# Two modulated transformer layers with latent and windowed attention and product-key experts

A Trainium2 kernel in Tile, and a series of changes to it. Each change is traced through the code, then its result is given.

For each of two layers the kernel projects queries, keys and values, runs latent attention and windowed attention per 128-token tile, applies the output projection, and lets `route` and `choose` pick sixteen experts per head. Tiles named in `DENSE` have their choices turned into one-hot gate tables and go through `dense_experts`, which streams the whole expert table through TensorE. The other tiles go through `experts`: `u_rows` gathers one table row per token for each of 128 choices and `dot` reduces it on VectorE, then `v_rows` gathers rows and accumulates them on VectorE, or on ScalarE with GpSimd. Gathered rows share the "gv" tag, and `behind` adds an edge that keeps the use of a row after the gather issued `LAG` steps later. Tile supplies semaphores and slots, and the dense part, with the remaining gathers spread through it, runs under `manual_schedule` with `free[0]` False.

## The inputs

The reference program's inputs, by name, type and shape:

~~~text
x: float32 [1, 512, 1024]
c: float32 [1, 1024]
ctx: float32 [1, 256, 1024]
c_ctx: float32 [1024]
ada_w: float32 [2, 1024, 6144]
ada_b: float32 [2, 6144]
norm1_g: float32 [2, 1024]
norm2_g: float32 [2, 1024]
w_in: float32 [2, 1024, 1440]
mla_qa_g: float32 [2, 384]
mla_wuq: float32 [2, 384, 768]
mla_kva_g: float32 [2, 256]
mla_wukv: float32 [2, 256, 1024]
mla_qn_g: float32 [2, 96]
mla_kn_g: float32 [2, 96]
swa_qn_g: float32 [2, 64]
swa_kn_g: float32 [2, 64]
swa_sink: float32 [2, 8]
w_out: float32 [2, 1024, 1024]
peer_wq: float32 [2, 1024, 2048]
peer_keys: float32 [2, 8, 2, 128, 128]
peer_u: float32 [2, 16384, 1024]
peer_v: float32 [2, 16384, 1024]
~~~

## The kernel

This version passes the check below. Parts that the changes do not touch are left out, as marked.

~~~python
import math
from contextlib import ExitStack
import numpy as np
import concourse.bass as bass
import concourse.tile as tile
from concourse import mybir
from concourse._compat import with_exitstack
import concourse._compat as _compat
def _warn_once_fixed(msg, *args, **kwargs):
    kwargs.pop("level", None)
_compat.warn_once_per_call_stack = _warn_once_fixed
_compat.log.warn_once_per_call_stack = _warn_once_fixed
try:
    bass.log.warn_once_per_call_stack = _warn_once_fixed
except Exception:
    pass
F32 = mybir.dt.float32
F32R = mybir.dt.float32r
BF = mybir.dt.bfloat16
I32 = mybir.dt.int32
U32 = mybir.dt.uint32
AF = mybir.ActivationFunctionType
OP = mybir.AluOpType
AX = mybir.AxisListType
D = 1024
S = 512
C = 256
L = 2
P = 128
KC = D // P
H = 8
NOPE, ROPE, QK, VD = 64, 32, 96, 64
QR, KVR = 384, 256
SD = 64
NK = 128
TK = 16
NE = NK * NK
EPS = 1e-6
BIG = 1e30
PEXP = 3
DENSE = ((0, 1, 2), (1, 2))
QB = 2
GT = 8
AR = 1
GC = 16
V16 = 2
O2B = 4
ONACT = 2
ET = mybir.EngineType
MANUAL = {ET.PE, ET.DVE, ET.Activation, ET.Pool, ET.SP}
SHARE = ((0, 1), (0, 0, 1))
LAG = 5
LATE = (8, 16)
SPILL = (40, 0)
AHEAD = (0.46, 0.48)
PARTS = ((0, 0), (0, 1), (1, 0))
COLS = {"qa": (0, 384), "sq": (384, 512), "kva": (896, 288), "sk": (1184, 256)}
PAIRS = [(a, b) for a in range(TK) for b in range(TK) if (a + 1) * (b + 1) <= TK]
NP_ = len(PAIRS)
ROW0 = [float(sum(TK // (b + 1) for b in range(a))) for a in range(TK)]
BLOCKS = []
_o = 0
for _a in range(TK):
    _w = TK // (_a + 1)
    if BLOCKS and BLOCKS[-1][3] == _w:
        BLOCKS[-1][2] += 1
    else:
        BLOCKS.append([_o, _a, 1, _w])
    _o += _w
@with_exitstack
def body(ctx: ExitStack, tc: tile.TileContext, I, out):
    nc = tc.nc
    cst = ctx.enter_context(tc.tile_pool(name="cst", bufs=1))
    wts = ctx.enter_context(tc.tile_pool(name="wts", bufs=4))
    gat = ctx.enter_context(tc.tile_pool(name="gat", bufs=5))
    exp = ctx.enter_context(tc.tile_pool(name="exp", bufs=1))
    psv = ctx.enter_context(tc.tile_pool(name="psv", bufs=1, space=bass.MemoryType.PSUM))
    att = tmp = rou = sm = psb = psm = None
    def mm():
        return psm.tile([P, 512], F32, tag="m0", name="m0")
    def m1():
        return psm.tile([P, 512], F32, tag="m1", name="m1", bufs=2)
    q_ps = m1
    sc_ps = mm
    def big():
        return psb.tile([P, 1024], F32, tag="big", name="big")
    def acc_ps():
        return psv.tile([P, 512], F32, tag="acc", name="acc")
    def gv_tile(n):
        return gat.tile([P, n], F32, tag="gv", name="gv", bufs=6)
    def tm(tag, shape, dt=F32, bufs=1):
        return tmp.tile(list(shape), dt, tag=tag, name=tag, bufs=bufs)
    def ex(tag, shape, dt=F32, bufs=1):
        return exp.tile(list(shape), dt, tag=tag, name=tag, bufs=bufs)
    io = cst.tile([P, P], F32, name="io")
    nc.gpsimd.iota(io, pattern=[[1, P]], base=0, channel_multiplier=0, allow_small_or_imprecise_dtypes=True)
    pi = cst.tile([P, 1], F32, name="pi")
    nc.gpsimd.iota(pi, pattern=[[1, 1]], base=0, channel_multiplier=1, allow_small_or_imprecise_dtypes=True)
    ident = cst.tile([P, P], F32, name="ident")
    nc.vector.tensor_scalar(ident, io, pi, None, op0=OP.is_equal)
    identb = cst.tile([P, P], BF, name="identb")
    nc.vector.tensor_copy(identb, ident)
    mlo = cst.tile([P, P], BF, name="mlo")
    nc.vector.tensor_scalar(mlo, io, pi, -BIG, op0=OP.is_lt, op1=OP.mult)
    mhi = cst.tile([P, P], BF, name="mhi")
    nc.vector.tensor_scalar(mhi, io, pi, -BIG, op0=OP.is_gt, op1=OP.mult)
    eps_t = cst.tile([P, 1], F32, name="eps_t")
    nc.vector.memset(eps_t, EPS)
    NT = {"lat": S // P, "ctx": C // P}
    hcur = {}
    for st, src in (("ctx", I["ctx"]), ("lat", I["x"])):
        for i in range(NT[st]):
            hcur[st, i] = src[i * P:(i + 1) * P, :]
    def h_store(st, i, t, dst=None, q=nc.sync):
        if dst is None:
            dst = tc.dram_tile([P, D], F32, name=f"h_{st}{i}")
        q.dma_start(dst, t)
        hcur[st, i] = dst
    def h_load(st, i, tag="hld", bufs=2, q=nc.sync):
        t = tm(tag, (P, D), bufs=bufs)
        q.dma_start(t, hcur[st, i])
        return t
    cT = cst.tile([P, KC, 2], F32, name="cT")
    nc.sync.dma_start(cT, I["cT"])
    sT = cst.tile([P, KC, 2], F32, name="sT")
    nc.scalar.activation(sT, cT, AF.Silu)
    J = {"lat": 0, "ctx": 1}
    def big_w(src, cn):
        ws = []
        for c in range(src.shape[0] // (2 * P)):
            w = wts.tile([P, 2, 512], F32, tag="w4", name="w4")
            nc.sync.dma_start(w[:, :, :cn], src[c * 2 * P:(c + 1) * 2 * P].rearrange("(k p) n -> p k n", p=P))
            ws += [w[:, j, :] for j in range(2)]
        return ws
    gates = {(l, i): tc.dram_tile([2, D], F32, name=f"gate{l}{i}") for l in range(L) for i in (2, 5)}
    def ada_w(l, r, k):
        ws = []
        for i in range(2):
            w = wts.tile([P, 2, 512], F32, tag="w4", name="adaw")
            nc.sync.dma_start(w.rearrange("p j n -> p (j n)"),
                              I["ada_w"][l][k * P:(k + 1) * P, (2 * r + i) * D:(2 * r + i + 1) * D])
            ws += [w[:, j, :] for j in range(2)]
        return ws
    def ada_w_early(after):
        def load(l, r, k):
            ws = []
            for i in range(2):
                w = gv_tile(2 * 512).rearrange("p (j n) -> p j n", j=2)
                if after is not None and (r, k, i) == (0, 0, 0):
                    nc.vector.tensor_copy(w[:, 0, 0:1], after)
                nc.gpsimd.dma_start(w.rearrange("p j n -> p (j n)"),
                                    I["ada_w"][l][k * P:(k + 1) * P, (2 * r + i) * D:(2 * r + i + 1) * D])
                ws += [w[:, j, :] for j in range(2)]
            return ws
        return load
    def ada(l, m, early=None):
        for r in range(3):
            load, ps_a, ps_t = (ada_w, mm, m1) if (l, r) == (0, 0) else (ada_w_early(early), acc_ps, acc_ps)
            ps = ps_a()
            for k in range(KC):
                w = load(l, r, k)
                for j in range(4):
                    nc.tensor.matmul(ps[32 * j:32 * j + 2, :], sT[:, k, :], w[j],
                                     start=(k == 0), stop=(k == KC - 1))
            rows = gv_tile(512)
            nc.gpsimd.dma_start(rows, I["ada_b"][l, r])
            for j in range(4):
                x = rows[32 * j:32 * j + 2, :]
                nc.vector.tensor_tensor(x, x, ps[32 * j:32 * j + 2, :], OP.add)
                i = 2 * r + j // 2
# ... lines 171 to 176 left out
            for i in (2 * r, 2 * r + 1):
                t = cst.tile([P, KC, 2], F32, tag=f"mod{i}", name=f"mod{i}", bufs=2)
                j = 2 * (i % 2)
                nc.vector.tensor_copy(t.rearrange("p (j c) v -> p j c v", j=2), pv[:, j:j + 2, :, 0:2])
                if i in (1, 4):
                    g = cst.tile([P, KC], F32, tag=f"ng{i}", name=f"ng{i}")
# ... lines 183 to 186 left out
            yield
    def gate_row(t, l, i, st, n, q=nc.gpsimd):
        q.dma_start(t, gates[l, i][J[st]:J[st] + 1, n * 512:n * 512 + t.shape[1]].to_broadcast(list(t.shape)))
        return t
    def rstd_of(ss, n):
        nc.scalar.activation(ss, ss, AF.Sqrt, bias=eps_t, scale=1.0 / n)
        nc.vector.reciprocal(ss, ss)
        return ss
    def rms_rows(src, n, junk=None):
        if junk is None:
            junk = tm("upd", (P, D), BF)
        ss = sm.tile([P, 1], F32, tag="ss", name="ss")
        nc.scalar.activation(junk[:, :n], src, AF.Square, accum_out=ss)
        return rstd_of(ss, n)
    def diag(r):
        d = sm.tile([P, P], F32, tag="diag", name="diag", bufs=2)
        nc.vector.tensor_scalar(d, ident, r, None, op0=OP.mult)
        return d
# ... lines 205 to 221 left out
    for t, w in (("m", ROPE), ("s", SD)):
        for f in ("cos_", "sin_"):
            trig[f + t] = cst.tile([P, S // P, w], F32, name=f + t)
            nc.sync.dma_start(trig[f + t], I[f + t])
    def layer_consts(l):
        k = {}
        n = 2 * QK + 2 * SD + H
        g = cst.tile([P, n], F32, tag="gains", name="gains")
# ... lines 230 to 234 left out
        cols = cst.tile([P, 9], F32, tag="gcols", name="gcols")
# ... lines 236 to 238 left out
        lat = cst.tile([P, 2], F32, tag="glat", name="glat")
# ... lines 240 to 260 left out
    def heads_ss(src, nh, w):
        sq = tm("pexp", (P, H * QK), bufs=PEXP)
        sqv = sq[:, :nh * w].rearrange("p (h w) -> p h w", w=w)
        nc.scalar.activation(sqv, src, AF.Square)
        ss = sm.tile([P, nh], F32, tag=f"hss{nh}", name="hss")
        nc.vector.reduce_sum(ss, sqv, axis=AX.X)
        return ss
    def low(ps, n):
        x = tm("lowr", (P, QR), bufs=2)
        dg = diag(rms_rows(ps[:, :n], n, x))
        nc.scalar.activation(x[:, :n], ps[:, :n], AF.Copy)
        return x, dg
# ... lines 273 to 286 left out
    def heads_T(q, dst, cols, gain):
        for b in range(2):
            pt = m1()
            for h in range(4):
                nc.tensor.transpose(pt[:QK, h * P:(h + 1) * P], q[:, b * 4 + h, :], ident)
            nc.scalar.activation(dst[:, b * 4:(b + 1) * 4, cols], pt[:QK, :].rearrange("p (h t) -> p h t", t=P),
                                 AF.Copy, scale=gain[:QK])
    def fm_tile(name):
        return att.tile([P, KC, P], F32, tag="aT", name=name, bufs=3)
    def proj(aT, w, cn):
        ps = mm()
        for k in range(KC):
            nc.tensor.matmul(ps[:, :cn], aT[:, k, :], w[k][:, :cn],
                             start=(k == 0), stop=(k == KC - 1))
        return ps
    def in_w(l, grp):
        c0, cn = COLS[grp]
        return big_w(I["w_in"][l][:, c0:c0 + cn], cn), cn
    def project_kv(l, st, tiles, aT, K, kv):
# ... lines 306 to 308 left out
        for j in range(len(tiles)):
            ps = proj(aT[j], w, cn)
            krs = sm.tile([P, 1, ROPE], F32, tag="krs", name="krs", bufs=2)
# ... lines 312 to 314 left out
        for j, i in enumerate(tiles):
# ... lines 316 to 320 left out
            s1 = sm.tile([P, 1], F32, tag="ss", name="ss")
            j2 = sm.tile([P, ROPE], F32, tag="j2", name="j2", bufs=2)
# ... lines 323 to 353 left out
    def project_q(l, st, tiles, aT, K, qs):
        qT = [att.tile([QK, H, P], F32, tag="qT", name="qT", bufs=2) for _ in tiles]
        sqT = [att.tile([P, H // 2, P], F32, tag="sqT", name="sqT", bufs=2) for _ in tiles]
# ... lines 357 to 359 left out
        for c in range(QR // P):
            t = wts.tile([P, H * QK], F32, tag="w4", name="wuq")
# ... lines 362 to 397 left out
    def soft(ps, n, scale, sink):
        m = sm.tile([P, 1], F32, tag="mx", name="mx")
        nc.vector.reduce_max(m, ps[:, :n], axis=AX.X)
        nb = sm.tile([P, 1], F32, tag="nb", name="nb")
        if sink is not None:
            nc.vector.tensor_scalar(m, m, scale, sink, op0=OP.mult, op1=OP.max)
            nc.vector.tensor_scalar(nb, m, -1.0, None, op0=OP.mult)
        else:
            nc.vector.tensor_scalar(nb, m, -scale, None, op0=OP.mult)
        e = tm("pexp", (P, H * QK), bufs=PEXP)
        su = sm.tile([P, 1], F32, tag="su", name="su")
        nc.scalar.activation(e[:, :n], ps[:, :n], AF.Exp, bias=nb, scale=scale, accum_out=su)
        if sink is not None:
            es = sm.tile([P, 1], F32, tag="es", name="es")
# ... lines 412 to 414 left out
        d = sm.tile([P, P], F32, tag="dsu", name="dsu", bufs=3)
        nc.scalar.activation(d, ident, AF.Copy, scale=su)
        return e, d
    def pair_pv(pe, n, vof, dst):
        nb = n // P
        po = mm()[:, :P]
        for b0 in range(0, nb, 2):
            bn = min(2, nb - b0)
            pt = m1()
            for b in range(bn):
                for x in range(2):
                    nc.tensor.matmul(pt[:, (2 * b + x) * P:(2 * b + x + 1) * P],
                                     pe[x][0][:, (b0 + b) * P:(b0 + b + 1) * P], pe[x][1], start=True, stop=True)
            eT = tm("peT", (P, 4, P), bufs=3)
            dv = eT[:, :2 * bn, :].rearrange("p b t -> p (b t)")
            nc.scalar.activation(dv, pt[:, :2 * bn * P], AF.Copy)
            for b in range(bn):
                for x in range(2):
                    nc.tensor.matmul(po[x * VD:(x + 1) * VD, :], vof(x, b0 + b), eT[:, 2 * b + x, :],
                                     start=(b0 + b == 0), stop=(b0 + b == nb - 1))
        nc.scalar.activation(dst, po, AF.Copy)
    def attend(l, st, i, qT, sqT, K, kv):
        nk = C if st == "ctx" else C + S
        oT = fm_tile("oT")
        for c in range(H // 2):
            yield
            pe = []
            for h in (2 * c, 2 * c + 1):
                ps = big()
                for k0 in range(0, nk, 512):
                    n = min(512, nk - k0)
                    nc.tensor.matmul(ps[:, k0:k0 + n], qT[:, h, :], kv["kT"][:, h, k0:k0 + n],
                                     start=True, stop=True)
                pe.append(soft(ps, nk, QK ** -0.5, None))
            pair_pv(pe, nk, lambda x, kt: kv["v"][:, kt, (2 * c + x) * VD:(2 * c + x + 1) * VD],
                    oT[:, c, :])
        j0, j1 = (0, 0) if st == "ctx" else (max(0, i - 1), min(NT[st], i + 2))
        nk2 = C + (j1 - j0) * P
        for c in range(H // 2):
# ... lines 454 to 456 left out
            for x in range(2):
                hp = x * SD
                q = sqT[hp:hp + SD, c, :]
                ps = big()
                nc.tensor.matmul(ps[:, :C], q, kv["skT"][hp:hp + SD, g, :C], start=True, stop=True)
                for j in range(j0, j1):
                    dst = ps[:, C + (j - j0) * P:C + (j - j0 + 1) * P]
                    nc.tensor.matmul(dst, q, kv["skT"][hp:hp + SD, g, C + j * P:C + (j + 1) * P],
                                     start=True, stop=(j == i))
                    if j != i:
                        nc.tensor.matmul(dst, identb, mlo if j < i else mhi, start=False, stop=True)
                pe.append(soft(ps, nk2, SD ** -0.5, K["sink"][:, 2 * c + x:2 * c + x + 1]))
            pair_pv(pe, nk2, lambda x, kt: kv["sv"][:, kt if kt < 2 else kt + j0, g * SD:(g + 1) * SD],
                    oT[:, 4 + c, :])
        return oT
    def out_proj(l, tiles, oT, m):
        pb = [big() for _ in tiles]
        for n in range(2):
            w = big_w(I["w_out"][l][:, n * 512:(n + 1) * 512], 512)
            for p, o in zip(pb, oT):
                for k in range(KC):
                    nc.tensor.matmul(p[:, n * 512:(n + 1) * 512], o[:, k, :], w[k], start=(k == 0), stop=(k == KC - 1))
            yield
        res = []
        for p, (st, i) in zip(pb, tiles):
            h = h_load(st, i)
            for n in range(2):
                cs = slice(n * 512, (n + 1) * 512)
                gb = gate_row(rou.tile([P, 512], F32, tag="gate", name="gate"), l, 2, st, n, nc.sync)
                u = tm("upd", (P, 512))
                nc.vector.tensor_tensor(u, p[:, cs], gb, OP.mult)
                nc.vector.tensor_tensor(h[:, cs], h[:, cs], u, OP.add)
            h_store(st, i, h)
            bT = fm_tile("bT")
            modulated_T(bT, h, m[4], m[3], J[st])
            yield
            if st == "lat" and i in DENSE[l]:
                bd = tc.dram_tile([P, KC, P], F32, name=f"bT_{i}")
                nc.sync.dma_start(bd, bT)
            else:
                bt = tm("hld", (P, D), bufs=2)
                for half in range(2):
                    ps = m1()
                    for c in range(4):
                        nc.tensor.transpose(ps[:, c * P:(c + 1) * P], bT[:, half * 4 + c, :], ident)
                    nc.scalar.activation(bt[:, half * 512:(half + 1) * 512], ps, AF.Copy)
                bd = tc.dram_tile([P, D], F32, name=f"b_{st}{i}")
                nc.sync.dma_start(bd, bt)
            res.append((bT, bd))
        return res
    def route(l, bTs):
        res = [(exp.tile([P, 16, TK], F32, tag="v16", name="v16", bufs=V16),
                exp.tile([P, 16, TK], U32, tag="i16", name="i16", bufs=V16)) for _ in bTs]
        n = len(bTs)
        z = 4 // n
        def best(hp, keys, q):
            ps = sc_ps()
            for x in range(z):
                for t in range(n):
                    c = slice((x * n + t) * P, (x * n + t + 1) * P)
                    nc.tensor.matmul(ps[:, c], q[:, c], keys[:, (hp + x) % 4, :], start=True, stop=True)
            for x in range(z):
                for t, (v16, i16) in enumerate(res):
                    s = ps[:, (x * n + t) * P:(x * n + t + 1) * P]
                    v, ix = v16[:, hp + x], i16[:, hp + x]
                    r = rou.tile([P, NK], F32, tag="mrep", name="mrep", bufs=1)
                    nc.vector.max(v[:, 0:8], s)
                    nc.vector.max_index(ix[:, 0:8], v[:, 0:8], s)
                    nc.vector.match_replace(r, v[:, 0:8], s, -3e38)
                    nc.vector.max(v[:, 8:16], r)
                    nc.vector.max_index(ix[:, 8:16], v[:, 8:16], r)
        pend = None
        for hp in range(0, 16, z):
            if hp % 4 == 0:
                keys = rou.tile([P, 4, NK], F32, tag="keys", name="keys", bufs=2)
                nc.sync.dma_start(keys, I["keysT"][l][:, hp:hp + 4, :])
            ps = q_ps()
            for x in range(z):
                yield
                w = wts.tile([P, KC, P], F32, tag="w4", name="wq")
                nc.sync.dma_start(w, I["wq"][l][hp + x])
                for t, bT in enumerate(bTs):
                    for k in range(KC):
                        c = slice((x * n + t) * P, (x * n + t + 1) * P)
                        nc.tensor.matmul(ps[:, c], w[:, k, :], bT[:, k, :], start=(k == 0), stop=(k == KC - 1))
            if pend:
                best(*pend)
            q = rou.tile([P, 512], F32, tag="pq", name="pq", bufs=1)
            nc.scalar.activation(q, ps, AF.Copy)
            pend = (hp, keys, q)
        best(*pend)
        return res
    def fold16(x):
        for n in (1, 2, 4, 8):
            y = x.rearrange("p (a z) k -> p a z k", z=2 * n)
            nc.vector.tensor_tensor(y[:, :, 0], y[:, :, 0], y[:, :, n], OP.add)
        return x[:, 0]
    def choose(v16, i16, dn):
        vv = v16.rearrange("p (h s) k -> p h s k", s=2)
        cand = exp.tile([P, H, NP_], F32, tag="cand", name="cand")
        for o, a, na, w in BLOCKS:
            for x in range(na if w > 1 else 1):
                if w > 1:
                    d_ = cand[:, :, o + x * w:o + (x + 1) * w]
                    x0 = vv[:, :, 0, a + x:a + x + 1].to_broadcast([P, H, w])
                    x1 = vv[:, :, 1, 0:w]
                else:
                    d_ = cand[:, :, o:o + na]
                    x0 = vv[:, :, 0, a:a + na]
                    x1 = vv[:, :, 1, 0:1].to_broadcast([P, H, na])
                nc.vector.tensor_tensor(d_, x0, x1, OP.add)
        cv = exp.tile([P, H, TK], F32, tag="cv", name="cv")
        ci = exp.tile([P, H, TK], U32, tag="ci", name="ci")
# ... lines 570 to 578 left out
        cb = exp.tile([P, TK, H], BF, tag="cb", name="cb")
        nc.vector.tensor_copy(cb, ci.rearrange("p h k -> p k h"))
        cb = cb.rearrange("p k h -> p (k h)")
        sb = exp.tile([P, 2, TK, H], BF, tag="sb", name="sb")
        nc.vector.tensor_copy(sb, i16.rearrange("p (h s) k -> p s k h", s=2))
        sd = exp.tile([P, 2, TK, H], BF, tag="sd", name="sd")
        nc.vector.tensor_copy(sd[:, :, 0], sb[:, :, 0])
        nc.vector.tensor_tensor(sd[:, :, 1:], sb[:, :, 1:], sb[:, :, :TK - 1], OP.subtract)
        m = exp.tile([P, TK, P], BF, tag="m16", name="m16")
        m4 = m.rearrange("p a (k h) -> p a k h", h=H)
        ij = exp.tile([P, 2, P], BF, tag="ij", name="ij")
        def look(x, steps, s_):
            for a in range(TK):
                nc.vector.tensor_scalar(m[:, a], x, steps[a], None, op0=OP.is_ge)
            nc.vector.tensor_tensor(m4, m4, sd[:, s_].unsqueeze(2).to_broadcast([P, TK, TK, H]), OP.mult)
            nc.vector.tensor_copy(ij[:, s_], fold16(m))
# ... lines 595 to 603 left out
        ef = exp.tile([P, P], F32, tag="ef" + dn, name="ef", bufs=2)
        nc.vector.scalar_tensor_tensor(ef, ij[:, 0], float(NK), ij[:, 1], op0=OP.mult, op1=OP.add)
        g = exp.tile([P, TK, H], F32, tag="g" + dn, name="g", bufs=2)
        ce = exp.tile([P, H, TK], F32, tag="ce", name="ce")
        nc.vector.tensor_tensor(ce, cv, cv[:, :, 0:1].to_broadcast([P, H, TK]), OP.subtract)
        nc.scalar.activation(ce, ce, AF.Exp)
        gs = exp.tile([P, H], F32, tag="gs", name="gs")
# ... lines 611 to 613 left out
        return ef, g.rearrange("p k h -> p (k h)")
    free = [True]
    def behind(ins, gather):
        if free[0]:
            tc.add_manual_dep(ins.ins, gather.ins.name,
                              mybir.DependencyInfo(mybir.DependencyClass.NoSync, mybir.DependencyReason.DATA), reason="lag")
    def u_rows(l, ef, g, bd):
        bt = gat.tile([P, D], F32, tag="btok", name="btok", bufs=1)
        nc.gpsimd.dma_start(bt, bd)
        idx = exp.tile([P, P], I32, tag="idx", name="idx", bufs=2)
        nc.vector.tensor_copy(idx, ef)
        a = exp.tile([P, P], F32, tag="a", name="a", bufs=2)
        got = []
        def dot(k, t):
            return nc.vector.tensor_tensor_reduce(out=t, in0=t, in1=bt, scale=1.0, scalar=0.0,
                                                  op0=OP.mult, op1=OP.add, accum_out=a[:, k:k + 1])
        for k in range(P):
            t = gat.tile([P, D], F32, tag="gv", name="u", bufs=6)
            ins = nc.gpsimd.indirect_dma_start(out=t, out_offset=None, in_=I[f"u{l}"],
                                               in_offset=bass.IndirectOffsetOnAxis(ap=idx[:, k:k + 1], axis=0))
            got.append((k, t))
            if len(got) > LAG:
                behind(dot(*got.pop(0)), ins)
            yield
        for x in got:
            dot(*x)
        nc.scalar.activation(a, a, AF.Gelu)
        nc.vector.tensor_tensor(a, a, g, OP.mult)
        return a
    def v_rows(l, st, i, ef, w, dst):
        if dst is None:
            dst = tc.dram_tile([P, D], F32, name=f"h_{st}{i}")
        idx = exp.tile([P, P], I32, tag="idx", name="idx", bufs=2)
        nc.vector.tensor_copy(idx, ef)
        accs = [gat.tile([P, D], F32, tag=f"vacc{x}", name="vacc", bufs=1) for x in range(2)]
        got, begun = [], set()
        def add(k, t):
            turns = SHARE[0 if free[0] else 1]
            x = turns[k % len(turns)]
            if k == P - 1 and len(begun) == 1:
# ... lines 654 to 658 left out
            elif x:
                ins = nc.scalar.activation(t, t, AF.Copy, scale=w[:, k:k + 1])
                nc.gpsimd.tensor_tensor(acc, acc, t, OP.add)
                return ins
            else:
                return nc.vector.scalar_tensor_tensor(acc, t, w[:, k:k + 1], acc, op0=OP.mult, op1=OP.add)
        for k in range(P):
            t = gv_tile(D)
            ins = nc.gpsimd.indirect_dma_start(out=t, out_offset=None, in_=I[f"v{l}"],
                                               in_offset=bass.IndirectOffsetOnAxis(ap=idx[:, k:k + 1], axis=0))
            got.append((k, t))
            if len(got) > LAG:
                behind(add(*got.pop(0)), ins)
            yield
# ... lines 673 to 678 left out
        h = gv_tile(D)
        nc.gpsimd.dma_start(h, hcur[st, i])
        nc.vector.tensor_tensor(h, h, acc, OP.add)
        nc.gpsimd.dma_start(dst, h)
        hcur[st, i] = dst
    def both(a, b):
        val = None
        live = [a, b]
        while live:
            for x in list(live):
                try:
                    next(x)
                    yield
                except StopIteration as e:
                    live.remove(x)
                    if x is a:
                        val = e.value
        return val
    def experts(jobs, together):
        prev = iter(())
        for n, (l, st, i, (ef, g), bd, dst) in enumerate(jobs):
            if n not in together:
                yield from prev
                prev = iter(())
            w = yield from both(u_rows(l, ef, g, bd), prev)
            prev = v_rows(l, st, i, ef, w, dst)
        yield from prev
    def one_hots(jobs, n, Gd):
# ... lines 707 to 710 left out
        ix = rou.tile([P, P], I32, tag="ix", name="ix")
        nc.vector.tensor_copy(ix, ps[:, :P])
        gT = rou.tile([P, P], F32, tag="gT", name="gT")
        nc.vector.tensor_copy(gT, ps[:, P:2 * P])
        ii = []
        for op, v in ((OP.logical_shift_right, 7), (OP.bitwise_and, NK - 1)):
            x = rou.tile([P, P], I32, tag="mrep", name="iy", bufs=1)
            nc.vector.tensor_scalar(x, ix, v, None, op0=op)
            y = rou.tile([P, P], F32, tag=f"i{v}", name="i12")
            nc.vector.tensor_copy(y, x)
            ii.append(y)
        i1, i2 = ii
        nT = rou.tile([P, P], F32, tag="nT", name="nT")
        nc.vector.tensor_scalar(nT, gT, -1.0, None, op0=OP.mult)
        for b in range(P // GT):
            ar = rou.tile([P, NK, GT], F32, tag="ar", name="ar", bufs=AR)
            for q in range(0, GT, 4):
                t0 = b * GT + q
                o1 = rou.tile([P, 4, NK], F32, tag="o1", name="o1", bufs=2)
                nc.vector.tensor_tensor(o1, io.unsqueeze(1).to_broadcast([P, 4, NK]),
                                        i1[:, t0:t0 + 4].unsqueeze(2).to_broadcast([P, 4, NK]), OP.is_equal)
                ps = acc_ps()
                for x in range(4):
                    o2 = rou.tile([P, NK], F32, tag="o2", name="o2", bufs=O2B)
                    c = slice(t0 + x, t0 + x + 1)
                    if x < ONACT:
                        nc.scalar.activation(o2, io, AF.Abs, bias=i2[:, c], scale=-1.0)
                        nc.scalar.activation(o2, o2, AF.Relu, bias=gT[:, c], scale=nT[:, c])
                    else:
                        nc.vector.tensor_scalar(o2, io, i2[:, c], gT[:, c], op0=OP.is_equal, op1=OP.mult)
                    nc.tensor.matmul(ps[:, x * NK:(x + 1) * NK], o1[:, x], o2, start=True, stop=True)
                nc.scalar.activation(ar[:, :, q:q + 4].rearrange("p i t -> p t i"),
                                     ps.rearrange("p (t i) -> p t i", i=NK), AF.Copy)
                yield
            nc.sync.dma_start(Gd[:, n * (P // GT) + b], ar)
    def dense_experts(l, jobs, Gd, m, den, psd):
        n = len(jobs)
        T = n * P
        NB = T // GT
        gate = gate_row(den.tile([P, D], F32, name="gate"), l, 5, "lat", 0)
        def split(hi, lo, x):
            nc.scalar.activation(hi, x, AF.Copy)
            nc.vector.tensor_tensor(lo, x, hi.bitcast(F32), OP.subtract)
        def fetch(src):
            x = wts.tile([P, D], F32, tag="w4", name="raw")
            nc.sync.dma_start(x, src)
            return x
        def parts(x, tag):
            y = den.tile([P, 2, D], F32R, tag=tag, name=tag, bufs=2)
            split(y[:, 0], y[:, 1], x)
            return y
        b = den.tile([P, 2, KC, T], F32R, name="b")
        for k in range(0, KC, 2):
            x = wts.tile([P, 2, T], F32, tag="w4", name="raw")
            for t, (_, _, _, bd, _) in enumerate(jobs):
                nc.sync.dma_start(x[:, :, t * P:(t + 1) * P], bd[:, k:k + 2, :])
            split(b[:, 0, k:k + 2], b[:, 1, k:k + 2], x)
        acc = [[psd.tile([P, 512], F32, tag=f"o{2 * t + x}", name="o") for x in range(2)] for t in range(n)]
        def down(e, W, v):
            for t in range(n):
                c = slice(t * P, (t + 1) * P)
                for a_, b_ in PARTS:
                    for x in range(2):
                        nc.tensor.matmul(acc[t][x], W[:, a_, c], v[:, b_, x * 512:(x + 1) * 512],
                                         start=(e == 0 and (a_, b_) == PARTS[0]), stop=(e == NK - 1 and (a_, b_) == PARTS[-1]))
# ... lines 776 to 782 left out
        for e in range(NK):
            if e % GC == 0:
                gc = []
                for x in range(0, NB, NB // 2):
                    gc.append(den.tile([P, NB // 2, GC, GT], F32, tag="G", name="G", bufs=3))
                    nc.sync.dma_start(gc[-1], Gd[:, x:x + NB // 2, e:e + GC, :])
            if e + 1 < NK:
                us[e + 1] = parts(ru.pop(e + 1), "u")
# ... lines 791 to 796 left out
            A = psd.tile([P, T], F32, tag="A", name="A")
            for k in range(KC):
                for a_, b_ in PARTS:
                    nc.tensor.matmul(A, u[:, a_, k * P:(k + 1) * P], b[:, b_, k], start=(k == 0 and (a_, b_) == PARTS[0]),
                                     stop=(k == KC - 1 and (a_, b_) == PARTS[-1]))
            w = den.tile([P, T], F32, tag="w", name="w", bufs=2)
            nc.scalar.activation(w, A, AF.Gelu)
# ... lines 804 to 806 left out
            W = den.tile([P, 2, T], F32R, tag="W", name="W", bufs=2)
# ... lines 808 to 812 left out
        for t, (i, _, _, _, dst) in enumerate(jobs):
            if dst is None:
                dst = tc.dram_tile([P, D], F32, name=f"h_lat{i}")
            h = wts.tile([P, D], F32, tag="w4", name="h")
            nc.sync.dma_start(h, hcur["lat", i])
            for x in range(2):
                cs = slice(x * 512, (x + 1) * 512)
                y = wts.tile([P, 512], F32, tag="w4", name="y")
# ... lines 821 to 837 left out
    kept = {}
    def go(l, st, i, m, got, js, ds):
        (v16, i16), bd = got.pop((st, i))
        dense = st == "lat" and i in DENSE[l]
        ef, g = yield from choose(v16, i16, "d" if dense else "")
        dst = out[i * P:(i + 1) * P, :] if l == L - 1 else None
        if dense:
            ds.append((i, ef, g, bd, dst))
        else:
            js.append((l, st, i, (ef, g), bd, dst))
    def run(*gens):
        for g in gens:
            for _ in g:
                pass
    def par(*gens):
        live = [[0, n, g] for g, n in gens]
        while live:
            x = min(live, key=lambda x: x[0] / x[1])
            x[0] += 1
            if next(x[2], x) is x:
                live.remove(x)
    mods = [[] for _ in range(L)]
    for l in range(L):
        m = mods[l]
        js, ds, got = [], [], {}
        Gd = tc.dram_tile([P, len(DENSE[l]) * P // GT, NK, GT], F32, name="Gd")
        with ExitStack() as es:
            pool = lambda nm, bufs, **k: es.enter_context(tc.tile_pool(name=f"{nm}{l}", bufs=bufs, **k))
# ... lines 866 to 868 left out
            K = layer_consts(l)
            kv = {"kT": att.tile([QK, H, C + S], F32, tag="kT", name="kT"),
                  "v": att.tile([P, (C + S) // P, H * VD], F32, tag="v", name="v"),
                  "skT": att.tile([P, 2, C + S], F32, tag="skT", name="skT"),
                  "sv": att.tile([P, (C + S) // P, 2 * SD], F32, tag="sv", name="sv")}
            qs, os, bs = {}, {}, {}
            def KV(st, *tiles):
                aT = norms(l, st, tiles, m, st == "lat")
                yield
                yield from project_kv(l, st, tiles, aT, K, kv)
            def Q(st, *tiles):
                aT = norms(l, st, tiles, m, False)
                yield
                yield from project_q(l, st, tiles, aT, K, qs)
            def KVQ(st, *tiles):
                aT = norms(l, st, tiles, m, False)
                yield
                yield from project_kv(l, st, tiles, aT, K, kv)
                yield from project_q(l, st, tiles, aT, K, qs)
            def A(st, i):
                os[st, i] = yield from attend(l, st, i, *qs.pop((st, i)), K, kv)
            def O(*tiles):
                res = yield from out_proj(l, tiles, [os.pop(x) for x in tiles], m)
                bs.update(zip(tiles, res))
            def R(*tiles):
                b = [bs.pop(x) for x in tiles]
                res = yield from route(l, [x[0] for x in b])
                for x, r, y in zip(tiles, res, b):
                    got[x] = r, y[1]
            def G(st, i):
                yield from go(l, st, i, m, got, js, ds)
            def GH(i):
                yield from go(l, "lat", i, m, got, js, ds)
                yield from one_hots(ds, len(ds) - 1, Gd)
            c, t = "ctx", "lat"
            if l == 0:
                a = ada(l, m)
# ... lines 906 to 919 left out
                run(G(t, 3))
            else:
                run(KV(c, 0, 1), KV(t, 0, 1), left, KV(t, 2, 3), Q(t, 0), A(t, 0), O((t, 0)))
                run(R((t, 0)), Q(t, 1), A(t, 1))
                run(G(t, 0), O((t, 1)), Q(t, 2, 3))
                par((A(t, 2), 8), (R((t, 1)), 16))
                run(O((t, 2)))
                par((A(t, 3), 8), (R((t, 2)), 16), (GH(1), 40))
                run(O((t, 3)))
                par((R((t, 3)), 16), (GH(2), 40))
                run(G(t, 3))
        with ExitStack() as es:
            den = es.enter_context(tc.tile_pool(name=f"den{l}", bufs=1))
            psd = es.enter_context(tc.tile_pool(name=f"psd{l}", bufs=1, space=bass.MemoryType.PSUM))
            rows = experts(js, ())
            n = 256 * len(js)
            dense = dense_experts(l, ds, Gd, m, den, psd)
            next(dense)
            for _ in range(int(n * AHEAD[l])):
                next(rows)
            es.enter_context(tc.manual_schedule(engines=MANUAL))
            free[0] = False
            rest = n - int(n * AHEAD[l]) - SPILL[l]
            for e, _ in enumerate(dense):
                for _ in range(rest * max(0, e + 1 - LATE[l]) // (NK - LATE[l]) - rest * max(0, e - LATE[l]) // (NK - LATE[l])):
                    next(rows, None)
            if not SPILL[l]:
                run(rows)
            left = rows
            free[0] = True
def _rope_tables(rot):
    q = rot // 4
    f = np.float32
    inv = (f(10000.0) ** (-np.arange(q, dtype=f) / f(q))).astype(f)
    rows = np.repeat(np.arange(S // 64, dtype=f), 64)
    cols = np.tile(np.arange(64, dtype=f), S // 64)
    ar, ac = rows[:, None] * inv, cols[:, None] * inv
    ang = np.concatenate([ar, ar, ac, ac], -1)
    sgn = np.concatenate([-np.ones(q), np.ones(q), -np.ones(q), np.ones(q)]).astype(f)
    lay = lambda t: np.ascontiguousarray(t.astype(f).reshape(S // P, P, rot).transpose(1, 0, 2))
    return lay(np.cos(ang)), lay(np.sin(ang) * sgn)
def kernel(**inputs):
    import concourse.bacc as bacc
    from concourse.bass_utils import run_bass_kernel_spmd
    n = {k: np.asarray(v) for k, v in inputs.items()}
    fm = lambda a, k: a.reshape(L, k, P).transpose(0, 2, 1)
    A = {}
    A["x"] = n["x"].reshape(S, D)
    A["ctx"] = n["ctx"].reshape(C, D)
    A["cT"] = np.stack([n["c"].reshape(D), n["c_ctx"]], -1).reshape(KC, P, 2).transpose(1, 0, 2)
    A["ada_w"] = n["ada_w"]
    A["ada_b"] = np.zeros((L, 3, 4, 32, 512), np.float32)
    A["ada_b"][:, :, :, :2] = n["ada_b"].reshape(L, 3, 4, 1, 512)
    A["ada_b"] = A["ada_b"].reshape(L, 3, P, 512)
    A["n1"], A["n2"] = fm(n["norm1_g"], KC), fm(n["norm2_g"], KC)
    A["w_in"] = n["w_in"]
    A["wuq"] = n["mla_wuq"]
    A["wukv"] = n["mla_wukv"].reshape(L, KVR, H, 2, 64).transpose(0, 1, 3, 2, 4).reshape(L, KVR, 1024)
    A["w_out"] = n["w_out"]
    A["wq"] = n["peer_wq"].reshape(L, KC, P, 16, P).transpose(0, 3, 2, 1, 4)
    A["keysT"] = n["peer_keys"].reshape(L, 16, NK, P).transpose(0, 3, 1, 2)
    A["gains"] = np.concatenate([n["mla_qn_g"], n["mla_kn_g"], n["swa_qn_g"], n["swa_kn_g"], n["swa_sink"]], -1)
# ... lines 982 to 986 left out
    for l in range(L):
        A[f"u{l}"], A[f"v{l}"] = n["peer_u"][l], n["peer_v"][l]
        A[f"uT{l}"] = n["peer_u"][l].reshape(NK, NK, KC, P).transpose(1, 3, 2, 0).reshape(NK, P, D)
    for nm, w in (("m", ROPE), ("s", SD)):
        A["cos_" + nm], A["sin_" + nm] = _rope_tables(w)
    A = {k: np.ascontiguousarray(v) for k, v in A.items()}
    nc = bacc.Bacc("TRN2", target_bir_lowering=False, num_devices=1)
    I = {k: nc.dram_tensor(k, v.shape, mybir.dt.from_np(v.dtype), kind="ExternalInput").ap() for k, v in A.items()}
    out = nc.dram_tensor("out_0_dram", (S, D), F32, kind="ExternalOutput").ap()
    with tile.TileContext(nc) as tc:
        body(tc, I, out)
    r = run_bass_kernel_spmd(nc, [A], core_ids=[0])
    return r.results[0]["out_0_dram"].reshape(1, S, D)
~~~

## The check

Each version is built for the chip and then run in the instruction-level simulator with its race detector on. The run must end, and the outputs must be finite and agree with the reference within bounds. A version can fail by a data race (a PSUM bank conflict among them), a semaphore race, a deadlock, NaN or inf, wrong values, a read of memory that it has not written, or a refusal by the build. The simulator fills memory that was never written with NaN and refuses most reads of bytes that still belong to an earlier tile. Tile gives a tile its slot at its first write; tiles of one tag take their slots in the order in which the code first writes them, while other ready work may be reordered; a deadlock over slots is found when the kernel is built.

## Change 1, to the kernel above

~~~diff
--- before.py
+++ after.py
@@ -931,7 +931,7 @@
         with ExitStack() as es:
             den = es.enter_context(tc.tile_pool(name=f"den{l}", bufs=1))
             psd = es.enter_context(tc.tile_pool(name=f"psd{l}", bufs=1, space=bass.MemoryType.PSUM))
-            rows = experts(js, ())
+            rows = experts(js, (1,))
             n = 256 * len(js)
             dense = dense_experts(l, ds, Gd, m, den, psd)
             next(dense)
~~~

The change passes `(1,)` instead of `()` to `experts`, so `u_rows` of the second job is interleaved with `v_rows` of the first through `both`. Two things are to be checked: whether the six "gv" slots cover the tiles that `u_rows` and `v_rows` hold at once under `LAG` and `behind`, and whether two slots each of "idx" and "a" keep both jobs' indices and weights until their last use.

`len(got) > LAG` first holds at `k` = 5, so `behind` places `dot(0)` after the gather of row u5, and the instruction that `add` returns for v0 after the gather of v5. The first job's `u_rows` runs alone for 128 steps and drains `got`, which leaves all six "gv" slots free. `both` then alternates, and u0, v0, u1, v1, u2, v2 take the six. The gather of u3 needs a seventh.

It waits for a release. u0 is released by `dot(0)`, which waits for the gather of u5; v0 waits for that of v5; the other four wait for still later gathers. All of these stand behind u3 in the tag's order, so the circle is closed. In code order eleven tiles, six u and five v, precede `dot(0)`. `free[0]` is still True: two jobs or more give at least int(512 * 0.46) = 235 early steps, and u3 is step 135.

The "idx" and "a" tags hold: v's "idx" takes the slot freed by gather 127 of the first `u_rows`, and each job has one "a". Neither opens the circle, so the build deadlocks.

Verdict: it deadlocks.

Result: the version deadlocked.

~~~text
DeadlockException: Deadlock detected!
Tile u_10422 (needed by I-10425, InstDMACopy from kernel.py::632) is waiting for a slot of tag 'gv' of pool 'gat' (bufs=6); all of that tag's slots are held by gv_10402, gv_10410, gv_10418, u_10393, u_10406, u_10414.
Tile gate_23008 (needed by I-23009, InstDMACopy from kernel.py::189) is waiting for a slot of tag 'gate' (without tag= or offset=, a tile's tag is its name) of pool 'rou1' (bufs=1); all of that tag's slots are held by gate_23003.
Tile keys_23177 (needed by I-23178, InstDMACopy from kernel.py::532) is waiting for a slot of tag 'keys' (without tag= or offset=, a tile's tag is its name) of pool 'rou1' (bufs=2); all of that tag's slots are held by keys_23058, keys_23103.
[cut]
~~~

## Change 2, to the kernel above

~~~diff
--- before.py
+++ after.py
@@ -49,7 +49,7 @@
 ET = mybir.EngineType
 MANUAL = {ET.PE, ET.DVE, ET.Activation, ET.Pool, ET.SP}
 SHARE = ((0, 1), (0, 0, 1))
-LAG = 5
+LAG = 4
 LATE = (8, 16)
 SPILL = (40, 0)
 AHEAD = (0.46, 0.48)
@@ -87,7 +87,7 @@
     def acc_ps():
         return psv.tile([P, 512], F32, tag="acc", name="acc")
     def gv_tile(n):
-        return gat.tile([P, n], F32, tag="gv", name="gv", bufs=6)
+        return gat.tile([P, n], F32, tag="gv", name="gv", bufs=5)
     def tm(tag, shape, dt=F32, bufs=1):
         return tmp.tile(list(shape), dt, tag=tag, name=tag, bufs=bufs)
     def ex(tag, shape, dt=F32, bufs=1):
@@ -628,7 +628,7 @@
             return nc.vector.tensor_tensor_reduce(out=t, in0=t, in1=bt, scale=1.0, scalar=0.0,
                                                   op0=OP.mult, op1=OP.add, accum_out=a[:, k:k + 1])
         for k in range(P):
-            t = gat.tile([P, D], F32, tag="gv", name="u", bufs=6)
+            t = gat.tile([P, D], F32, tag="gv", name="u", bufs=5)
             ins = nc.gpsimd.indirect_dma_start(out=t, out_offset=None, in_=I[f"u{l}"],
                                                in_offset=bass.IndirectOffsetOnAxis(ap=idx[:, k:k + 1], axis=0))
             got.append((k, t))
@@ -993,7 +993,7 @@
     nc = bacc.Bacc("TRN2", target_bir_lowering=False, num_devices=1)
     I = {k: nc.dram_tensor(k, v.shape, mybir.dt.from_np(v.dtype), kind="ExternalInput").ap() for k, v in A.items()}
     out = nc.dram_tensor("out_0_dram", (S, D), F32, kind="ExternalOutput").ap()
-    with tile.TileContext(nc) as tc:
+    with tile.TileContext(nc, schedule_with_timeline_sim=True) as tc:
         body(tc, I, out)
     r = run_bass_kernel_spmd(nc, [A], core_ids=[0])
     return r.results[0]["out_0_dram"].reshape(1, S, D)
~~~

The change lowers `LAG` from 5 to 4, cuts the "gv" tag from six slots to five, and builds with `schedule_with_timeline_sim=True`. Two things are to be checked: whether the order made with that option lets every tile get its slot, in the `manual_schedule` part too, and whether five "gv" slots suffice for the `LAG` + 1 tiles of `u_rows` and `v_rows` and for `ada`'s tiles.

Under either setting, tiles of one tag are first written in code order, and only other ready work moves. A free slot can therefore go only to the next tile of its tag, so a ready instruction stays ready whichever one is placed before it. The edges of `behind` also run forward in code: the gather of row k + 4 is written before the use of row k. Reordering alone thus closes no circle; only a count above `bufs` could. Under `manual_schedule`, `free[0]` is False and no edge is added; the code puts the use of row k after gather k + 4 and before gather k + 5.

`len(got) > LAG` first holds with five entries, so rows 0 to 4 fill five slots, the use of row 0 needs only gather 4, and row 5 takes its slot. `together` is empty, so two lists never overlap. After the loop `got` has four rows, `gb` makes five, and `h` takes a slot that the last `add` calls free. `ada_w_early` fills two tiles per `k`, read by the four matmuls that follow, and `rows` is one tile. Every tile gets its slot.

Verdict: it passes the check.

Result: the version passed the check.

## Change 3, to the kernel above

~~~diff
--- before.py
+++ after.py
@@ -87,7 +87,7 @@
     def acc_ps():
         return psv.tile([P, 512], F32, tag="acc", name="acc")
     def gv_tile(n):
-        return gat.tile([P, n], F32, tag="gv", name="gv", bufs=6)
+        return gat.tile([P, n], F32, tag="gv", name="gv", bufs=5)
     def tm(tag, shape, dt=F32, bufs=1):
         return tmp.tile(list(shape), dt, tag=tag, name=tag, bufs=bufs)
     def ex(tag, shape, dt=F32, bufs=1):
@@ -628,7 +628,7 @@
             return nc.vector.tensor_tensor_reduce(out=t, in0=t, in1=bt, scale=1.0, scalar=0.0,
                                                   op0=OP.mult, op1=OP.add, accum_out=a[:, k:k + 1])
         for k in range(P):
-            t = gat.tile([P, D], F32, tag="gv", name="u", bufs=6)
+            t = gat.tile([P, D], F32, tag="gv", name="u", bufs=5)
             ins = nc.gpsimd.indirect_dma_start(out=t, out_offset=None, in_=I[f"u{l}"],
                                                in_offset=bass.IndirectOffsetOnAxis(ap=idx[:, k:k + 1], axis=0))
             got.append((k, t))
@@ -931,7 +931,7 @@
         with ExitStack() as es:
             den = es.enter_context(tc.tile_pool(name=f"den{l}", bufs=1))
             psd = es.enter_context(tc.tile_pool(name=f"psd{l}", bufs=1, space=bass.MemoryType.PSUM))
-            rows = experts(js, ())
+            rows = experts(js, (1,))
             n = 256 * len(js)
             dense = dense_experts(l, ds, Gd, m, den, psd)
             next(dense)
~~~

The change cuts the "gv" tag from six slots to five with `LAG` at 5, and passes `(1,)` to `experts`, interleaving the second job's `u_rows` with the first's `v_rows`. Two things are to be checked: whether "idx" and "a" hold both jobs' values until last use, and whether five "gv" slots let every gather proceed without waiting for work that `behind` places after it.

`u_rows` and `v_rows` each fill one "idx" tile, in the order first u, second u, first v. The first is last read by gather 127 of the first job, so the third takes its slot while the second stays live. The first job's "a" serves `v_rows` as `w` while the second job's is written. Two slots each hold these.

The first job's `u_rows` meets an empty `prev`, so it runs alone. With `LAG` = 5, `len(got) > LAG` first holds at six entries, and `behind(dot(*got.pop(0)), ins)` places `dot(0)` after gather u5; `free[0]` is True. Rows u0 to u4 fill the five "gv" slots. Gather u5 waits for a slot, u0's slot waits for `dot(0)`, and `dot(0)` waits for gather u5. The dots of u1 to u4 stand behind still later gathers, so no slot opens and the circle is closed.

The interleaving is a second fault: u0, v0, u1, v1, u2 would fill five slots with no use allowed yet. It begins after 128 steps, whereas the first circle closes on the sixth gather.

Verdict: it deadlocks.

Result: the version deadlocked.

~~~text
DeadlockException: Deadlock detected!
Tile u_9766 (needed by I-9769, InstDMACopy from kernel.py::632) is waiting for a slot of tag 'gv' of pool 'gat' (bufs=5); all of that tag's slots are held by u_9746, u_9750, u_9754, u_9758, u_9762.
Tile btok_10388 (needed by I-10389, InstDMACopy from kernel.py::622) is waiting for a slot of tag 'btok' (without tag= or offset=, a tile's tag is its name) of pool 'gat' (bufs=1); all of that tag's slots are held by btok_9741.
Tile idx_10398 (needed by I-10399, InstTensorCopy from kernel.py::647) is waiting for a slot of tag 'idx' (without tag= or offset=, a tile's tag is its name) of pool 'exp' (bufs=2); all of that tag's slots are held by idx_10390, idx_9743.
[cut]
~~~

## Change 4, on top of change 2

~~~diff
--- before.py
+++ after.py
@@ -931,7 +931,7 @@
         with ExitStack() as es:
             den = es.enter_context(tc.tile_pool(name=f"den{l}", bufs=1))
             psd = es.enter_context(tc.tile_pool(name=f"psd{l}", bufs=1, space=bass.MemoryType.PSUM))
-            rows = experts(js, ())
+            rows = experts(js, (1,))
             n = 256 * len(js)
             dense = dense_experts(l, ds, Gd, m, den, psd)
             next(dense)
~~~

The change passes `(1,)` to `experts`, so the second job's `u_rows` alternates with the first job's `v_rows`, with `LAG` at 4 and five "gv" slots. Two things are to be checked: whether the tiles waiting in both `got` lists fit the "gv" slots under the edges of `behind`, and whether Pool's order under `manual_schedule` lets each `add` release its tile before a gather needs that slot.

The first job's `u_rows` runs alone: with `LAG` = 4, `dot(0)` stands behind gather u4, and five rows fit five slots. After 128 steps it drains `got`, and `both` begins to alternate with all five "gv" slots free. u0, v0, u1, v1, u2 take them. The next tile in the tag's order is v2, and its gather finds no slot.

`behind` has `dot(0)` wait for the second job's gather u4, and the instruction that `add` returns for v0 wait for gather v4. The tag's order is v2, u3, v3, u4, v4, so both gathers stand behind v2. v2 waits for a release, the release waits for u4 or v4, and those wait for v2. u1, v1 and u2 are tied to gathers later still. Nine tiles, five u and four v, precede `dot(0)` in code, against five slots.

Pool's order under `manual_schedule` is not what decides: two jobs or more give at least int(512 * 0.46) = 235 steps before that block, and v2 is step 134, with `free[0]` True. The build deadlocks there.

Verdict: it deadlocks.

Result: the version deadlocked.

~~~text
DeadlockException: Deadlock detected!
Tile gv_10418 (needed by I-10421, InstDMACopy from kernel.py::667) is waiting for a slot of tag 'gv' (without tag= or offset=, a tile's tag is its name) of pool 'gat' (bufs=5); all of that tag's slots are held by gv_10402, gv_10410, u_10393, u_10406, u_10414.
Tile gate_23008 (needed by I-23009, InstDMACopy from kernel.py::189) is waiting for a slot of tag 'gate' (without tag= or offset=, a tile's tag is its name) of pool 'rou1' (bufs=1); all of that tag's slots are held by gate_23003.
Tile keys_23177 (needed by I-23178, InstDMACopy from kernel.py::532) is waiting for a slot of tag 'keys' (without tag= or offset=, a tile's tag is its name) of pool 'rou1' (bufs=2); all of that tag's slots are held by keys_23058, keys_23103.
[cut]
~~~
